# A change to a kernel

A Trainium2 kernel in raw Bass. Each change is traced through the code before it is run; then its result is given, and at the end why.

## The inputs

From the reference program:

~~~python
D_MODEL = 2048
BATCH = 1
SEQ = 256
DEPTH = 1
EPS = 1e-6
HALF_STEP = 0.5
MIX_WIDTH = D_MODEL
A_WIDTH = MIX_WIDTH // 2
A_HEAD_DIM = 128
A_HEADS = A_WIDTH // A_HEAD_DIM
A_CHUNK = 128
B_WIDTH = MIX_WIDTH - A_WIDTH
B_HEAD_DIM = 64
B_HEADS = B_WIDTH // B_HEAD_DIM
B_GROUPS = 2
B_STATE = 128
B_CONV = 4
B_CHUNK = 256
B_CONV_DIM = B_WIDTH + 2 * B_GROUPS * B_STATE
DT_MIN = 0.001
DT_MAX = 0.1
IN_PROJ_DIM = 2 * A_WIDTH + B_WIDTH + B_CONV_DIM + B_HEADS
D_FF = 5504
kernel_name = 'hybrid_gmlp_ssd_macaron_block'
~~~

The reference program's inputs, by name, type and shape:

~~~text
x: float32 [1, 256, 2048]
ffn1_norm_pre: float32 [1, 2048]
ffn1_norm_post: float32 [1, 2048]
ffn1_w_gate: float32 [1, 2048, 5504]
ffn1_w_up: float32 [1, 2048, 5504]
ffn1_w_down: float32 [1, 5504, 2048]
mix_norm_pre: float32 [1, 2048]
mix_norm_post: float32 [1, 2048]
w_in: float32 [1, 2048, 4624]
sgu_norm: float32 [1, 1024]
w_spatial: float32 [1, 8, 128, 128]
b_spatial: float32 [1, 8, 128]
conv_w: float32 [1, 4, 1536]
conv_b: float32 [1, 1536]
dt_bias: float32 [1, 16]
a_log: float32 [1, 16]
d_skip: float32 [1, 16]
ssm_norm: float32 [1, 1024]
w_out: float32 [1, 2048, 2048]
ffn2_norm_pre: float32 [1, 2048]
ffn2_norm_post: float32 [1, 2048]
ffn2_w_gate: float32 [1, 2048, 5504]
ffn2_w_up: float32 [1, 2048, 5504]
ffn2_w_down: float32 [1, 5504, 2048]
~~~

## The kernel

This version passes the check below. Parts that the changes do not touch are left out, as marked.

~~~python
import concourse.bass as bass
from concourse import mybir
from contextlib import ExitStack
F32 = mybir.dt.float32
F32R = mybir.dt.float32r
ACT = mybir.ActivationFunctionType
ALU = mybir.AluOpType
P = 128
EPS = 1e-6
RAW_SLOTS = 4
CHUNK = 16
def hybrid_block(nc, x_in, f1_pre, f1_post, f1_gate, f1_up, f1_down, mix_pre, mix_post, w_in,
                 sgu_norm, w_spatial, b_spatial, conv_w, conv_b, dt_bias, a_log, d_skip, ssm_norm,
                 w_out, f2_pre, f2_post, f2_gate, f2_up, f2_down, out):
    T, D = x_in.shape[1], x_in.shape[2]
    TT = T // P
    KD = D // P
    KF = f1_gate.shape[2] // P
    A_HEADS = w_spatial.shape[1]
    A_WIDTH = A_HEADS * P
    SSM_HEADS = dt_bias.shape[1]
    PAIRS = SSM_HEADS // 2
# ... lines 23 to 25 left out
    PAD = TAPS - 1
# ... lines 27 to 33 left out
    DOWN = [KF // 4 + (1 if c < KF % 4 else 0) for c in range(4)]
    DOWN_AT = [sum(DOWN[:c]) for c in range(4)]
    W_TILES = 1 + CONV_TILES + A_HEADS + PAIRS + A_HEADS
    n, t, first = 0, 0, {}
    for name, tiles, chunks in (("gate1", KF, 2 * KF), ("down1", KD, 4 * KD), ("proj", W_TILES, W_TILES),
                                ("wout", KD, KD), ("gate2", KF, 2 * KF), ("down2", KD, 4 * KD)):
        first[name] = (n, t)
# ... lines 41 to 85 left out
    with ctx:
        at = [(nc.sbuf_base + 31) // 32 * 32]
        def place(name, shape, dtype=F32, offset=None):
            size = 4
            for s in shape[1:]:
                size *= s
            if offset is None:
                offset = at[0]
                at[0] += (size + 31) // 32 * 32
            return nc.alloc_sbuf_tensor_at(name, shape, dtype, offset=offset)
        raw = place("raw", [P, RAW_SLOTS, CHUNK, P])
        high = place("high", [P, 2, CHUNK, P], F32R)
        low = place("low", [P, 2, CHUNK, P], F32R)
        x = place("x", [P, KD, T])
        xg = place("xg", [P, KD, 2 * T], F32R)
        y_at = at[0]
        y = place("y", [P, KD, T])
        low_half = place("low_half", [P, 2, T])
        gate_up = place("gate_up", [P, 2, T])
# ... lines 105 to 110 stand in the diff
        h = place("h", [P, KF, 2 * T], F32R)
        h_end = at[0]
        square_sum = gate_up[:, 0, :]
        squares = gate_up[:, 1, :]
        at[0] = h_at
# ... lines 116 to 125 stand in the diff
        at[0] = mixed_end
        x_rows = place("x_rows", [P, TT, B_WIDTH])
# ... lines 128 to 136 left out
        proj = place("proj", [P, 2, T])
# ... lines 138 to 161 left out
        x_nat = place("x_nat", [P, TT, D])
# ... lines 163 to 167 left out
        acc = [psum("acc0", [P, 2, 512]), psum("acc1", [P, 2, 512])]
        bank_turn = psum("bank_turn", [P, 512])
# ... lines 170 to 175 stand in the diff
        raw_loaded = [sem(f"raw_loaded{s}") for s in range(RAW_SLOTS)]
        high_ready, low_ready, high_used, low_used = (
            sem(s) for s in ("high_ready", "low_ready", "high_used", "low_used"))
        low_half_ready, acc_read = sem("low_half_ready"), sem("acc_read")
# ... lines 180 to 193 stand in the diff
        proj_ready, conv_started, conv_step, conv_act_ready = (
            sem(s) for s in ("proj_ready", "conv_started", "conv_step", "conv_act_ready"))
        turned, turn_read = sem("turned"), sem("turn_read")
        summed, sum_read = sem("summed"), sem("sum_read")
# ... lines 198 to 214 left out
        def at_least(eng, s, value):
            if not (isinstance(value, int) and value <= 0):
                eng.wait_ge(s, value)
        def f32(ap):
            return ap.bitcast(F32)
        def spread(ap, shape, *axes):
            for a in axes:
                ap = ap.unsqueeze(a)
            return ap.to_broadcast(shape)
        def param(name, index):
            c = column[name] + index
            return params[:, c:c + 1]
        def phase(name):
            n0, t0 = first[name]
            return n0, n0 % RAW_SLOTS, t0, t0 % 2
        PRE = {"gate1": 0, "proj": 1, "gate2": 2}
# ... lines 231 to 237 stand in the diff
                s %= RAW_SLOTS
                at_least(sp, low_ready, n - (RAW_SLOTS - 1))
                sp.dma_start(raw[:, s, 0:blocks, :], source).then_inc(raw_loaded[s], 16)
            def rows(w):
                return w[0].rearrange("(k p) f -> p k f", p=P)
            def gate_up_tile(n, s, gate, up, j):
                load(n, s, rows(gate)[:, :, bass.ds(j * P, P)], KD)
# ... lines 245 to 261 stand in the diff
                load(n0 + i, s0 + i, rows(w_in)[:, :, c:c + P], KD)
            n0, s0, _, _ = phase("wout")
            with sp.Fori(0, KD // 4) as i:
                for u in range(4):
                    load(i * 4 + (n0 + u), s0 + u, rows(w_out)[:, :, bass.ds(i * (4 * P) + u * P, P)], KD)
            ffn(*FFNS[1])
            out_rows = out[0].rearrange("(t p) d -> p t d", p=P)
            for g in range(4):
                cols = slice(g * 4 * P, (g + 1) * 4 * P)
# ... lines 271 to 276 left out
        def _(act):
            def split_high(n, s, blocks):
                s %= RAW_SLOTS
                act.wait_ge(raw_loaded[s], n * 4 + (16 - 4 * s))
                at_least(act, high_used, n - 1)
                at_least(act, low_ready, n - 1)
                act.activation(high[:, s % 2, 0:blocks, :], raw[:, s, 0:blocks, :],
                               ACT.Copy).then_inc(high_ready, 1)
            def take_low_half(n_end, t, parity, banks):
                act.wait_ge(low_used, n_end + 1)
# ... lines 287 to 345 stand in the diff
                with act.Fori(0, KD // 2 - 1) as i:
                    for u in range(2):
                        tile(i * 8 + (n0 + 4 * u), s0, i * 2 + (t0 + u), p0 + u, i * 2 + u,
# ... lines 349 to 356 stand in the diff
                act.dma_start(params_nat[c:c + rows, 0, :],
                              vector[0].rearrange("(j p) -> j p", p=P)).then_inc(params_loaded, 16)
            act.dma_start(params_nat[0:TAPS * CONV_TILES, 1, :],
# ... lines 360 to 373 stand in the diff
            act.dma_start(b_rows[:].rearrange("p h t -> p (h t)"),
                          b_spatial.rearrange("l h t -> l (h t)").to_broadcast([P, A_HEADS * P])
# ... lines 376 to 411 left out
            def mixer_job(kind, k):
# ... lines 413 to 434 left out
                elif kind == "group_norm":
# ... lines 436 to 438 left out
                    qs = slice(k * GROUP_PAIRS, (k + 1) * GROUP_PAIRS)
                    act.activation(mixed[:, PAIRS + k * GROUP_PAIRS:PAIRS + (k + 1) * GROUP_PAIRS, 0:T],
                                   x_conv[:, qs, :], ACT.Copy).then_inc(yb_high_ready, 1)
                elif kind == "gating":
# ... lines 443 to 465 stand in the diff
                               ACT.Copy).then_inc(out_copied_act, 1)
        @block.vector
        def _(dve):
            def split_low(n, s, blocks):
                s %= RAW_SLOTS
                dve.wait_ge(high_ready, n + 1)
# ... lines 472 to 486 stand in the diff
                dve.wait_ge(h_high_ready, f + 1)
                dve.tensor_tensor(h[:, bass.ds(j, 1), T:2 * T], total[:].unsqueeze(1),
                                  f32(h[:, bass.ds(j, 1), 0:T]), ALU.subtract).then_inc(h_ready, 1)
            def result_tile(t, parity, r):
                dve.wait_ge(low_half_ready, t + 1)
# ... lines 492 to 536 stand in the diff
                        tile(i * 8 + (n0 + 4 * u), s0, i * 2 + (t0 + u), p0 + u, i * 2 + (r0 + u),
# ... lines 538 to 559 stand in the diff
                for k in range(1, TAPS):
                    at_least(dve, conv_step, PAD * c + k - 1)
                    dve.scalar_tensor_tensor(conv[:], conv_in[:, c % 2, k:k + T],
                                             param("conv_w", k * CONV_TILES + c), conv[:], ALU.mult,
                                             ALU.add).then_inc(conv_step, 1)
# ... lines 565 to 569 left out
            def mixer_job(kind, k):
# ... lines 571 to 649 left out
                elif kind == "gating":
# ... lines 651 to 657 left out
                    dve.tensor_tensor(gated[:], gated[:], u_act[:, k % 2, :],
                                      ALU.mult).then_inc(ya_raw_ready, 1)
                    dve.wait_ge(ya_high_ready, k + 1)
# ... lines 661 to 682 stand in the diff
                                end_banks[(2 * g) % 4][:]).then_inc(out_copied, 1)
        @block.gpsimd
        def _(pool):
            pool.memset(params_nat[:], 0.0).then_inc(params_cleared, 1)
            pool.memset(ones[:], 1.0).then_inc(consts_ready, 1)
            pool.memset(ident[:], 0.0).then_inc(consts_ready, 1)
# ... lines 689 to 719 stand in the diff
            pool.memset(causal[:], 1.0).then_inc(masks_ready, 1)
# ... lines 721 to 723 left out
            pool.wait_ge(mixer_loaded, 6 * 16)
# ... lines 725 to 731 stand in the diff
                pool.tensor_tensor(x_conv[:, q, :], x_conv[:, q, :], z_gate[:, q % 2, :],
                                   ALU.mult).then_inc(y_gated, 1)
                pool.wait_ge(y_gated, q + 1)
                pool.tensor_tensor(y_square[:], x_conv[:, q, :], x_conv[:, q, :],
                                   ALU.mult).then_inc(y_square_ready, 1)
# ... lines 737 to 754 left out
            for i, (kind, k, _) in enumerate(PROJ):
                pool.wait_ge(acc_read, t0 + i + 1)
                if kind == "conv":
                    at_least(pool, conv_step, PAD * (k - 1))
                    to = conv_in[:, k % 2, PAD:PAD + T]
                else:
# ... lines 761 to 767 stand in the diff
                if i >= 1 and before == "v":
                    square_v(kb)
                for job, q in JOBS[i]:
                    if job == "diag":
# ... lines 772 to 774 left out
                        pool.tensor_tensor(diag[:], spread(ident[:], shape, 1, 1),
                                           spread(decay_sum[:, 2 * q:2 * q + 2, :], shape, 3),
                                           ALU.mult).then_inc(diag_ready, 1)
                        pool.wait_ge(turn_read, TURNS.index(("x_rows", q)) + 1)
                        for t in range(TT):
                            rows = x_rows[:, t, q * P:(q + 1) * P].rearrange("p (e d) -> p e d", e=2)
# ... lines 781 to 795 stand in the diff
                    if wait_for is not None:
                        wait_for(k0 + b)
# ... lines 798 to 842 stand in the diff
                    for c in range(4):
                        pe.wait_ge(h_ready, which * KF + DOWN_AT[c] + DOWN[c])
                        chunk(n + c, s0 + c, DOWN[c], h, DOWN_AT[c], acc[parity % 2][:, 0, :],
                              c == 0, c == 3)
# ... lines 847 to 853 stand in the diff
            pe.wait_ge(params_loaded, 16 * (len(PARAM_ROWS) + 1))
# ... lines 855 to 872 stand in the diff
                at_least(pe, turn_read, n)
# ... lines 874 to 879 left out
            def mixer_job(kind, k):
# ... lines 881 to 932 left out
                elif kind == "v_norm":
                    sum_begins(job)
                    pe.wait_ge(v_sum_ready, A_HEADS)
                    for t in range(TT):
                        last = pe.matmul(bank_sum[:, t:t + 1], v_sum[:, t * P:(t + 1) * P], ones[:, 0:1],
# ... lines 938 to 944 left out
                elif kind == "gating":
                    sum_begins(job)
                    pe.wait_ge(v_rows_ready, TT)
                    for c in range(TT):
                        last = pe.matmul(bank_sum[:, c * P:(c + 1) * P], v_rows[:, c, k * P:(k + 1) * P],
# ... lines 950 to 961 stand in the diff
            order = list(range(A_HEADS, KD)) + list(range(A_HEADS))
            def mixed_ready(k):
                if k == order[0]:
# ... lines 965 to 967 left out
            with pe.Fori(0, KD // 4) as i:
                for u in range(4):
# ... lines 970 to 981 stand in the diff
                        pe.wait_ge((out_copied, out_copied_act)[t], g - 1)
                    for k in range(4):
                        last = transpose(end_banks[n % 4][:, k * P:(k + 1) * P],
# ... lines 985 to 1005 left out
~~~

## The check

Each version is built for the chip and then run in the instruction-level simulator with its race detector on. The run must end, and the outputs must be finite and agree with the reference within bounds. A version can fail by a data race, a semaphore race, a deadlock, NaN or inf, wrong values, a read of memory that it has not written, or a refusal by the build. The simulator fills memory that was never written with NaN and refuses most reads of bytes that still belong to an earlier tile. The race detector takes semaphore waits and drains, with what follows from them, as order. Queue order serves between TensorE's matmuls and transposes, except in the row-tile case below; on another engine it does not order a compute instruction's write after an earlier compute instruction's read, whatever the distance. It also counts as data races, when nothing orders them, two engines on one PSUM bank and 32-partition quadrant, reads included; two matmuls from different row tiles of one tiling mode into one bank and quadrant; and two Pool instructions in which different Q7 cores both read or both write the same 16 partitions, the cores being counted from each operand's start partition. A wait on an engine's compute instruction covers its earlier compute instructions. Most reads of SBUF or PSUM bytes last written under another tensor's name are refused, padding included.

## Change 1, to the kernel above

~~~diff
--- before.py
+++ after.py
@@ -105,6 +105,7 @@
         total = place("total", [P, T])
         pre_scale = place("pre_scale", [P, T])
         ident = place("ident", [P, P])
+        root_table_scratch = place("root_table_scratch", [P, 1])
         ones = place("ones", [P, P])
         params = place("params", [P, PARAMS])
         h_at = at[0]
@@ -116,10 +117,10 @@
         mixed = place("mixed", [P, KD, 2 * T], F32R)
         mixed_end = at[0]
         at[0] = h_at
-        post_scale = place("post_scale", [P, T])
-        variance = place("variance", [P, T])
-        squares4 = place("squares4", [P, 4, T])
-        square_sum4 = place("square_sum4", [P, 4, T])
+        x_squares = place("x_squares", [P, KD, T])
+        token_inverse = place("token_inverse", [P, TT])
+        token_scale = place("token_scale", [P, TT])
+        scale_diag = place("scale_diag", [P, TT, P])
         w_rows = place("w_rows", [P, A_HEADS, P])
         causal = place("causal", [P, P])
         assert at[0] <= mixed_end
@@ -170,6 +171,7 @@
         bank_decay = psum("bank_decay", [P, 512])
         bank_mix = psum("bank_mix", [P, 512])
         bank_sum = psum("bank_sum", [P, 512])
+        bank_spread = bank_mix
         end_banks = [bank_turn, bank_decay, bank_mix, bank_sum]
         def sem(name):
             return ctx.enter_context(nc.semaphore(name))
@@ -180,14 +182,18 @@
         scaled_ready, silu_ready, product_ready, h_high_ready, h_ready = (
             sem(s) for s in ("scaled_ready", "silu_ready", "product_ready", "h_high_ready", "h_ready"))
         squares_ready, square_sum_ready = sem("squares_ready"), sem("square_sum_ready")
-        row_sums, variance_ready, inverse_ready, scale_ready = (
-            sem(s) for s in ("row_sums", "variance_ready", "inverse_ready", "scale_ready"))
-        y_scaled, x_ready, x_half_ready = sem("y_scaled"), sem("x_ready"), sem("x_half_ready")
+        row_sums, variance_ready, inverse_ready, root_ready, diag_made, scale_spread = (
+            sem(s) for s in ("row_sums", "variance_ready", "inverse_ready", "root_ready", "diag_made",
+                             "scale_spread"))
+        pre_scale_ready = sem("pre_scale_ready")
+        y_ready, y_scaled, x_ready = sem("y_ready"), sem("y_scaled"), sem("x_ready")
         xg_high_ready, xg_ready = sem("xg_high_ready"), sem("xg_ready")
-        squares4_ready, square_sum4_ready = sem("squares4_ready"), sem("square_sum4_ready")
+        x_squares_ready, last_squares_ready, x_square_sum_ready = (
+            sem(s) for s in ("x_squares_ready", "last_squares_ready", "x_square_sum_ready"))
         consts_ready, x_loaded, params_cleared, params_loaded, params_turned, params_ready = (
             sem(s) for s in ("consts_ready", "x_loaded", "params_cleared", "params_loaded",
                              "params_turned", "params_ready"))
+        root_table = sem("root_table")
         x_turned, out_turned, out_copied, out_copied_act, stored = (
             sem(s) for s in ("x_turned", "out_turned", "out_copied", "out_copied_act", "stored"))
         mixer_loaded, masks_ready, w_masked = sem("mixer_loaded"), sem("masks_ready"), sem("w_masked")
@@ -231,7 +237,12 @@
         FFNS = [("gate1", "down1", f1_gate, f1_up, f1_down), ("gate2", "down2", f2_gate, f2_up, f2_down)]
         POST = [("down1", "f1_post", 0.25), ("wout", "mix_post", 1.0), ("down2", "f2_post", 0.25)]
         GAIN = ["f1_pre", "mix_pre", "f2_pre"]
-        PAIR_ROUNDS = KF // 2
+        PAIR_ROUNDS = (KF - 2) // 2
+        REST = list(range(1 + 2 * PAIR_ROUNDS, KF))
+        GROUP = 2
+        X_GROUPS = KD // GROUP
+        def x_tiles(g):
+            return slice(GROUP * g, GROUP * (g + 1))
         @block.sync
         def _(sp):
             def load(n, s, source, blocks):
@@ -245,17 +256,22 @@
                 load(n + 1, s + 1, rows(up)[:, :, bass.ds(j * P, P)], KD)
             def ffn(gate_phase, down_phase, gate, up, down):
                 n0, s0, _, _ = phase(gate_phase)
-                for u in range(2):
-                    gate_up_tile(n0 + 2 * u, s0 + 2 * u, gate, up, u)
+                for j in range(3):
+                    gate_up_tile(n0 + 2 * j, s0 + 2 * j, gate, up, j)
                 with sp.Fori(1, PAIR_ROUNDS) as i:
-                    for u in range(2):
+                    for u in (1, 2):
                         gate_up_tile(i * 4 + (n0 + 2 * u), s0 + 2 * u, gate, up, i * 2 + u)
-                gate_up_tile(n0 + 2 * (KF - 1), s0 + 2 * (KF - 1), gate, up, KF - 1)
+                for j in REST:
+                    gate_up_tile(n0 + 2 * j, s0 + 2 * j, gate, up, j)
                 n0, s0, _, _ = phase(down_phase)
                 with sp.Fori(0, KD) as d:
                     for c in range(4):
                         load(d * 4 + (n0 + c), s0 + c,
                              rows(down)[:, DOWN_AT[c]:DOWN_AT[c] + DOWN[c], bass.ds(d * P, P)], DOWN[c])
+            for q in range(4):
+                cols = slice(q * (D // 4), (q + 1) * (D // 4))
+                sp.dma_start(x_nat[:, :, cols], x_in[0].rearrange("(t p) d -> p t d", p=P)[:, :, cols]
+                             ).then_inc(x_loaded, 16)
             ffn(*FFNS[0])
             n0, s0, _, _ = phase("proj")
             for i, (_, _, c) in enumerate(PROJ):
@@ -287,59 +303,70 @@
                 at_least(act, acc_read, t)
                 act.activation(low_half[:, 0:banks, :], acc[parity % 2][:, 0:banks, T:2 * T],
                                ACT.Copy).then_inc(low_half_ready, 1)
-            def hidden_tile(n, s, t, parity, j, f, blocks):
+            def hidden_tile(n, s, t, parity, j, f, blocks, norm=None):
                 split_high(n + 2, s + 2, blocks[0])
                 take_low_half(n + 1, t, parity, 2)
                 split_high(n + 3, s + 3, blocks[1])
+                if norm is not None:
+                    root(2 * norm, 1.0)
                 act.wait_ge(scaled_ready, f + 1)
                 act.activation(gate_up[:, 0, :], gate_up[:, 0, :], ACT.Silu).then_inc(silu_ready, 1)
                 act.wait_ge(product_ready, f + 1)
                 act.activation(h[:, bass.ds(j, 1), 0:T], total[:].unsqueeze(1),
                                ACT.Copy).then_inc(h_high_ready, 1)
-            def result_tile(n_end, t, parity, d, r, gain, split):
+            def result_tile(n_end, t, parity, d, r, gain, split, norm=None):
+                if norm is not None:
+                    b, scale = norm
+                    act.activation(root_table_scratch[:], ones[:, 0:1], ACT.Sqrt).then_inc(root_table, 1)
+                    act.wait_ge(root_table, b + 1)
                 take_low_half(n_end, t, parity, 1)
-                if split is not None:
+                if norm is None and split is not None:
                     split_high(*split)
                 act.wait_ge(acc_read, t + 1)
-                act.activation(y[:, bass.ds(d, 1), :], total[:].unsqueeze(1), ACT.Copy,
-                               scale=gain(d))
                 at_least(act, square_sum_ready, r)
                 act.activation(squares, total[:], ACT.Square).then_inc(squares_ready, 1)
-            def root(m, scale, to):
+                if norm is not None:
+                    root(2 * b + 1, scale)
+                act.activation(y[:, bass.ds(d, 1), :], total[:].unsqueeze(1), ACT.Copy,
+                               scale=gain(d)).then_inc(y_ready, 1)
+                if norm is not None and split is not None:
+                    split_high(*split)
+            def root(m, scale):
                 act.wait_ge(inverse_ready, m + 1)
-                act.activation(to, variance[:], ACT.Sqrt, scale=scale).then_inc(scale_ready, 1)
+                act.activation(token_scale[:], token_inverse[:], ACT.Sqrt, scale=scale).then_inc(root_ready, 1)
             def pre_norm(p):
-                for g in range(4):
-                    act.wait_ge(x_ready, 4 * p + g + 1)
-                    if p == 0:
-                        act.wait_ge(x_half_ready, g + 1)
-                    for k in range(4 * g, 4 * g + 4):
+                for g in range(X_GROUPS):
+                    act.wait_ge(x_ready, X_GROUPS * p + g + 1)
+                    for k in range(GROUP * g, GROUP * (g + 1)):
                         act.activation(xg[:, k, 0:T], x[:, k, :], ACT.Copy,
                                        scale=param(GAIN[p], k)).then_inc(xg_high_ready, 1)
-                    at_least(act, square_sum4_ready, 4 * p + g)
-                    act.activation(squares4[:], x[:, 4 * g:4 * g + 4, :],
-                                   ACT.Square).then_inc(squares4_ready, 1)
-                root(2 * p, 1.0, pre_scale[:])
+                    if 0 < g:
+                        act.activation(x_squares[:, x_tiles(g - 1), :], x[:, x_tiles(g - 1), :],
+                                       ACT.Square).then_inc(x_squares_ready, 1)
             def ffn(which, gate_phase, down_phase, post_name):
                 n0, s0, t0, p0 = phase(gate_phase)
-                pre_norm(PRE[gate_phase])
+                p = PRE[gate_phase]
+                pre_norm(p)
+                hidden_tile(n0, s0, t0, p0, 0, which * KF, [CHUNK, CHUNK], norm=p)
                 with act.Fori(0, PAIR_ROUNDS) as i:
-                    for u in range(2):
+                    for u in (1, 2):
                         hidden_tile(i * 4 + (n0 + 2 * u), s0 + 2 * u, i * 2 + (t0 + u), p0 + u,
                                     i * 2 + u, i * 2 + (which * KF + u), [CHUNK, CHUNK])
-                j = KF - 1
-                hidden_tile(n0 + 2 * j, s0 + 2 * j, t0 + j, p0 + j, j, which * KF + j, DOWN[0:2])
+                for j in REST:
+                    hidden_tile(n0 + 2 * j, s0 + 2 * j, t0 + j, p0 + j, j, which * KF + j,
+                                [CHUNK, CHUNK] if j < KF - 1 else DOWN[0:2])
                 down(which, down_phase, post_name)
             def down(which, down_phase, post_name):
                 n0, s0, t0, p0 = phase(down_phase)
-                r0 = 2 * which * KD
-                def tile(n, s, t, parity, d, r, gain, after):
+                b = 2 * which
+                r0 = b * (KD - 1)
+                def tile(n, s, t, parity, d, r, gain, after, norm=None):
                     split_high(n + 2, s + 2, DOWN[2])
                     split_high(n + 3, s + 3, DOWN[3])
                     if after is not None:
                         split_high(n + 4, s + 4, after[0])
                     result_tile(n + 3, t, parity, d, r, gain,
-                                None if after is None else (n + 5, s + 5, after[1]))
+                                None if after is None else (n + 5, s + 5, after[1]), norm)
                 def gain_at(d):
                     c = column[post_name]
                     return params[:, bass.ds(d + c, 1)]
@@ -349,8 +376,8 @@
                              i * 2 + (r0 + u), gain_at, DOWN[0:2])
                 for d in (KD - 2, KD - 1):
                     after = DOWN[0:2] if d < KD - 1 else None if which == 1 else [CHUNK, CHUNK]
-                    tile(n0 + 4 * d, s0, t0 + d, p0 + d, d, r0 + d, gain_at, after)
-            act.dma_start(x_nat[:], x_in[0].rearrange("(t p) d -> p t d", p=P)).then_inc(x_loaded, 16)
+                    tile(n0 + 4 * d, s0, t0 + d, p0 + d, d, r0 + d, gain_at, after,
+                         (b, POST[b][2]) if d == KD - 1 else None)
             act.wait_ge(params_cleared, 1)
             for name, vector in PARAM_ROWS:
                 c, rows = column[name], vector.shape[1] // P
@@ -360,14 +387,8 @@
                           conv_w[0].rearrange("k (j p) -> (k j) p", p=P)).then_inc(params_loaded, 16)
             split_high(0, 0, CHUNK)
             split_high(1, 1, CHUNK)
-            for g in range(4):
-                act.wait_ge(x_turned, 2 * g + 2)
-                act.activation(x[:, 4 * g:4 * g + 4, P:2 * P],
-                               end_banks[(2 * g + 1) % 4][:].rearrange("p (k t) -> p k t", k=4),
-                               ACT.Copy).then_inc(x_half_ready, 1)
             act.wait_ge(params_ready, 1)
             ffn(0, "gate1", "down1", "f1_post")
-            root(1, POST[0][2], post_scale[:])
             pre_norm(1)
             n0, s0, t0, p0 = phase("proj")
             act.dma_start(w_rows[:], w_spatial[0].rearrange("h t s -> t h s")).then_inc(mixer_loaded, 16)
@@ -443,23 +464,31 @@
                     act.wait_ge(ya_raw_ready, k + 1)
                     act.activation(mixed[:, k, 0:T], gated[:], ACT.Copy).then_inc(ya_high_ready, 1)
             for i in range(W_TILES):
+                if i == 0:
+                    split_high(n0 + 2, s0 + 2, CHUNK)
                 take_low_half(n0 + i, t0 + i, p0 + i, 1)
                 if i >= 1 and PROJ[i - 1][0] == "conv":
                     conv_silu(PROJ[i - 1][1])
-                split_high(n0 + i + 2, s0 + i + 2, CHUNK)
+                if i > 0:
+                    split_high(n0 + i + 2, s0 + i + 2, CHUNK)
+                else:
+                    root(2, 1.0)
                 activate(i)
                 for job in JOBS[i]:
                     mixer_job(*job)
             n0, s0, t0, p0 = phase("wout")
             c = column["mix_post"]
-            with act.Fori(0, KD // 4) as i:
+            def out_tile(n, s, t, parity, d, r, norm=None):
+                result_tile(n, t, parity, d, r, lambda d: params[:, bass.ds(d + c, 1)],
+                            (n + 2, s + 2, CHUNK), norm)
+            with act.Fori(0, KD // 4 - 1) as i:
                 for u in range(4):
-                    result_tile(i * 4 + (n0 + u), i * 4 + (t0 + u), p0 + u, i * 4 + u, i * 4 + (KD + u),
-                                lambda d: params[:, bass.ds(d + c, 1)],
-                                (i * 4 + (n0 + u + 2), s0 + u + 2, CHUNK))
-            root(3, POST[1][2], post_scale[:])
+                    out_tile(i * 4 + (n0 + u), s0 + u, i * 4 + (t0 + u), p0 + u, i * 4 + u,
+                             i * 4 + (KD - 1 + u))
+            for d in range(KD - 4, KD):
+                out_tile(n0 + d, s0 + d, t0 + d, p0 + d, d, KD - 1 + d,
+                         (1, POST[1][2]) if d == KD - 1 else None)
             ffn(1, "gate2", "down2", "f2_post")
-            root(5, POST[2][2], post_scale[:])
             for g in range(4):
                 act.wait_ge(out_turned, 2 * g + 2)
                 act.activation(out_nat[:, 1, g * 512:(g + 1) * 512], end_banks[(2 * g + 1) % 4][:],
@@ -472,15 +501,20 @@
                 at_least(dve, low_used, n - 1)
                 dve.tensor_tensor(low[:, s % 2, 0:blocks, :], raw[:, s, 0:blocks, :],
                                   f32(high[:, s % 2, 0:blocks, :]), ALU.subtract).then_inc(low_ready, 1)
-            def hidden_tile(n, s, t, parity, j, f, blocks):
+            def hidden_tile(n, s, t, parity, j, f, blocks, norm=None):
                 split_low(n + 2, s + 2, blocks[0])
                 dve.wait_ge(low_half_ready, t + 1)
                 dve.tensor_tensor(gate_up[:], acc[parity % 2][:, :, 0:T], low_half[:],
                                   ALU.add).then_inc(acc_read, 1)
+                if norm is not None:
+                    scale_diagonal(2 * norm)
+                    split_low(n + 3, s + 3, blocks[1])
+                    take_pre_scale(norm)
                 dve.wait_ge(acc_read, t + 1)
                 dve.tensor_tensor(gate_up[:], gate_up[:], spread(pre_scale[:], [P, 2, T], 1),
                                   ALU.mult).then_inc(scaled_ready, 1)
-                split_low(n + 3, s + 3, blocks[1])
+                if norm is None:
+                    split_low(n + 3, s + 3, blocks[1])
                 dve.wait_ge(silu_ready, f + 1)
                 dve.tensor_tensor(total[:], gate_up[:, 0, :], gate_up[:, 1, :],
                                   ALU.mult).then_inc(product_ready, 1)
@@ -492,45 +526,78 @@
                 at_least(dve, squares_ready, r)
                 dve.tensor_tensor(total[:], acc[parity % 2][:, 0, 0:T], low_half[:, 0, :],
                                   ALU.add).then_inc(acc_read, 1)
-            def inverse(m):
+            def scale_diagonal(m):
                 dve.wait_ge(row_sums, m + 1)
-                dve.tensor_scalar(variance[:], bank_sum[:, 0:T], 1.0 / D, EPS, ALU.mult,
+                dve.tensor_scalar(token_inverse[:], bank_sum[:, 0:TT], 1.0 / D, EPS, ALU.mult,
                                   ALU.add).then_inc(variance_ready, 1)
                 dve.wait_ge(variance_ready, m + 1)
-                dve.reciprocal(variance[:], variance[:]).then_inc(inverse_ready, 1)
+                dve.reciprocal(token_inverse[:], token_inverse[:]).then_inc(inverse_ready, 1)
+                dve.wait_ge(root_ready, m + 1)
+                for t in range(TT):
+                    last = dve.tensor_scalar(scale_diag[:, t, :], ident[:], token_scale[:, t:t + 1], None,
+                                             ALU.mult)
+                last.then_inc(diag_made, 1)
+            def take_pre_scale(p):
+                dve.wait_ge(scale_spread, 2 * p + 1)
+                dve.tensor_copy(pre_scale[:], bank_spread[:, 0:T]).then_inc(pre_scale_ready, 1)
+                dve.wait_ge(pre_scale_ready, p + 1)
+            def scale_y(b, g):
+                ys = y[:, x_tiles(g), :]
+                dve.tensor_tensor(ys, ys, spread(bank_spread[:, 0:T], [P, GROUP, T], 1),
+                                  ALU.mult).then_inc(y_scaled, 1)
             def post_norm(b):
-                inverse(2 * b + 1)
-                dve.wait_ge(scale_ready, 2 * b + 2)
-                for g in range(4):
-                    ys = y[:, 4 * g:4 * g + 4, :]
-                    dve.tensor_tensor(ys, ys, spread(post_scale[:], [P, 4, T], 1),
-                                      ALU.mult).then_inc(y_scaled, 1)
-            def pre_norm(p):
-                for k in range(KD):
+                scale_diagonal(2 * b + 1)
+                dve.wait_ge(scale_spread, 2 * b + 2)
+                dve.wait_ge(y_ready, KD * (b + 1))
+            def x_low(p, g):
+                for k in range(GROUP * g, GROUP * (g + 1)):
                     dve.wait_ge(xg_high_ready, KD * p + k + 1)
                     dve.scalar_tensor_tensor(xg[:, k, T:2 * T], x[:, k, :], param(GAIN[p], k),
                                              f32(xg[:, k, 0:T]), ALU.mult,
                                              ALU.subtract).then_inc(xg_ready, 1)
-                inverse(2 * p)
-                dve.wait_ge(scale_ready, 2 * p + 1)
+            def add_squares(p):
+                for c in range(1, 4):
+                    if c < 3:
+                        dve.wait_ge(x_squares_ready, (X_GROUPS - 1) * p + 2 * c + 2)
+                    else:
+                        dve.wait_ge(x_squares_ready, (X_GROUPS - 1) * (p + 1))
+                        dve.wait_ge(last_squares_ready, p + 1)
+                    if c > 1:
+                        dve.wait_ge(x_square_sum_ready, 3 * p + c - 1)
+                    dve.tensor_tensor(x_squares[:, 0:4, :], x_squares[:, 0:4, :],
+                                      x_squares[:, 4 * c:4 * c + 4, :], ALU.add
+                                      ).then_inc(x_square_sum_ready, 1)
+            AHEAD = 3
+            def update(b):
+                post_norm(b)
+                for g in range(AHEAD):
+                    scale_y(b, g)
+                n, s = (first["proj"], first["gate2"])[b][0] + 1, (first["proj"], first["gate2"])[b][0] + 1
+                split_low(n, s, CHUNK)
+                for g in range(X_GROUPS):
+                    x_low(b + 1, g)
+                    if g + AHEAD < X_GROUPS:
+                        scale_y(b, g + AHEAD)
+                add_squares(b + 1)
             def ffn(which, gate_phase, down_phase):
                 n0, s0, t0, p0 = phase(gate_phase)
-                pre_norm(PRE[gate_phase])
+                hidden_tile(n0, s0, t0, p0, 0, which * KF, [CHUNK, CHUNK], norm=PRE[gate_phase])
                 with dve.Fori(0, PAIR_ROUNDS) as i:
-                    for u in range(2):
+                    for u in (1, 2):
                         hidden_tile(i * 4 + (n0 + 2 * u), s0 + 2 * u, i * 2 + (t0 + u), p0 + u,
                                     i * 2 + u, i * 2 + (which * KF + u), [CHUNK, CHUNK])
-                j = KF - 1
-                hidden_tile(n0 + 2 * j, s0 + 2 * j, t0 + j, p0 + j, j, which * KF + j, DOWN[0:2])
+                for j in REST:
+                    hidden_tile(n0 + 2 * j, s0 + 2 * j, t0 + j, p0 + j, j, which * KF + j,
+                                [CHUNK, CHUNK] if j < KF - 1 else DOWN[0:2])
                 n0, s0, t0, p0 = phase(down_phase)
                 r0 = 2 * which * KD
-                def tile(n, s, t, parity, r, after):
+                def tile(n, s, t, parity, r, after, last=False):
                     split_low(n + 2, s + 2, DOWN[2])
                     split_low(n + 3, s + 3, DOWN[3])
                     if after is not None:
                         split_low(n + 4, s + 4, after[0])
                     result_tile(t, parity, r)
-                    if after is not None:
+                    if after is not None and not last:
                         split_low(n + 5, s + 5, after[1])
                 with dve.Fori(0, KD // 2 - 1) as i:
                     for u in range(2):
@@ -538,22 +605,27 @@
                              DOWN[0:2])
                 for d in (KD - 2, KD - 1):
                     after = DOWN[0:2] if d < KD - 1 else None if which == 1 else [CHUNK, CHUNK]
-                    tile(n0 + 4 * d, s0, t0 + d, p0 + d, r0 + d, after)
-                post_norm(2 * which)
+                    tile(n0 + 4 * d, s0, t0 + d, p0 + d, r0 + d, after, d == KD - 1)
             split_low(0, 0, CHUNK)
             split_low(1, 1, CHUNK)
             dve.wait_ge(params_turned, 1)
             dve.tensor_copy(params[:, 0:FIRST_ROWS], bank_sum[:, 0:FIRST_ROWS])
             dve.tensor_copy(params[:, FIRST_ROWS:PARAMS],
                             bank_sum[:, P:P + PARAMS - FIRST_ROWS]).then_inc(params_ready, 1)
-            for g in range(4):
-                dve.wait_ge(x_turned, 2 * g + 1)
-                dve.tensor_copy(x[:, 4 * g:4 * g + 4, 0:P],
-                                end_banks[(2 * g) % 4][:].rearrange("p (k t) -> p k t", k=4)
+            for g in range(X_GROUPS):
+                dve.wait_ge(x_turned, g + 1)
+                dve.tensor_copy(x[:, x_tiles(g), :],
+                                end_banks[g % 4][:].rearrange("p (k t) -> p k t", k=GROUP)
                                 ).then_inc(x_ready, 1)
-            dve.wait_ge(params_ready, 1)
+                if g == 0:
+                    dve.wait_ge(params_ready, 1)
+                dve.wait_ge(x_ready, g + 1)
+                if g > 0:
+                    x_low(0, g - 1)
+            x_low(0, X_GROUPS - 1)
+            add_squares(0)
             ffn(0, "gate1", "down1")
-            pre_norm(1)
+            update(0)
             n0, s0, t0, p0 = phase("proj")
             def conv_taps(c):
                 dve.wait_ge(conv_started, c + 1)
@@ -661,22 +733,35 @@
                     dve.tensor_tensor(mixed[:, k, T:2 * T], gated[:], f32(mixed[:, k, 0:T]),
                                       ALU.subtract).then_inc(ya_ready, 1)
             for i, (kind, k, _) in enumerate(PROJ):
+                if i == 0:
+                    split_low(n0 + 2, s0 + 2, CHUNK)
                 dve.wait_ge(low_half_ready, t0 + i + 1)
-                at_least(dve, proj_ready, i)
-                dve.tensor_tensor(total[:], acc[(p0 + i) % 2][:, 0, 0:T], low_half[:, 0, :],
+                at_least(dve, proj_ready, i - 1)
+                dve.tensor_tensor(gate_up[:, i % 2, :], acc[(p0 + i) % 2][:, 0, 0:T], low_half[:, 0, :],
                                   ALU.add).then_inc(acc_read, 1)
-                split_low(n0 + i + 2, s0 + i + 2, CHUNK)
+                if i > 0:
+                    split_low(n0 + i + 2, s0 + i + 2, CHUNK)
+                else:
+                    scale_diagonal(2)
+                    take_pre_scale(1)
                 if kind == "conv":
                     conv_taps(k)
                 for job in JOBS[i]:
                     mixer_job(*job)
             n0, s0, t0, p0 = phase("wout")
-            with dve.Fori(0, KD // 4) as i:
+            with dve.Fori(0, KD // 4 - 1) as i:
                 for u in range(4):
                     result_tile(i * 4 + (t0 + u), p0 + u, i * 4 + (KD + u))
                     split_low(i * 4 + (n0 + u + 2), s0 + u + 2, CHUNK)
-            post_norm(1)
+            for d in range(KD - 4, KD):
+                result_tile(t0 + d, p0 + d, KD + d)
+                if d < KD - 1:
+                    split_low(n0 + d + 2, s0 + d + 2, CHUNK)
+            update(1)
             ffn(1, "gate2", "down2")
+            post_norm(2)
+            for g in range(X_GROUPS):
+                scale_y(2, g)
             for g in range(4):
                 dve.wait_ge(out_turned, 2 * g + 1)
                 dve.tensor_copy(out_nat[:, 0, g * 512:(g + 1) * 512],
@@ -689,31 +774,27 @@
             pool.wait_ge(consts_ready, 2)
             pool.affine_select(out=ident[:], in_=ident[:], pattern=[[-1, P]], compare_op=ALU.not_equal,
                                fill=1.0, base=0, channel_multiplier=1).then_inc(consts_ready, 1)
-            def sum_squares4(p):
-                for g in range(4):
-                    pool.wait_ge(squares4_ready, 4 * p + g + 1)
-                    if g == 0:
-                        pool.tensor_copy(square_sum4[:], squares4[:]).then_inc(square_sum4_ready, 1)
-                    else:
-                        pool.wait_ge(square_sum4_ready, 4 * p + g)
-                        pool.tensor_tensor(square_sum4[:], square_sum4[:], squares4[:],
-                                           ALU.add).then_inc(square_sum4_ready, 1)
             def sum_squares(b):
                 pool.wait_ge(squares_ready, b * KD + 1)
                 pool.tensor_copy(square_sum, squares).then_inc(square_sum_ready, 1)
-                with pool.Fori(1, KD) as d:
+                with pool.Fori(1, KD - 1) as d:
                     pool.wait_ge(squares_ready, d + (b * KD + 1))
-                    pool.wait_ge(square_sum_ready, d + b * KD)
+                    pool.wait_ge(square_sum_ready, d + b * (KD - 1))
                     pool.tensor_tensor(square_sum, square_sum, squares, ALU.add).then_inc(square_sum_ready, 1)
-            def add_residual(b, g):
-                pool.wait_ge(y_scaled, 4 * b + g + 1)
-                xs = x[:, 4 * g:4 * g + 4, :]
-                pool.tensor_tensor(xs, xs, y[:, 4 * g:4 * g + 4, :], ALU.add).then_inc(x_ready, 1)
-            sum_squares4(0)
+            def add_residual(b):
+                for g in range(X_GROUPS):
+                    pool.wait_ge(y_scaled, X_GROUPS * b + g + 1)
+                    xs = x[:, x_tiles(g), :]
+                    pool.tensor_tensor(xs, xs, y[:, x_tiles(g), :], ALU.add).then_inc(x_ready, 1)
+            def last_squares(p):
+                pool.wait_ge(x_ready, X_GROUPS * (p + 1))
+                xs = x[:, x_tiles(X_GROUPS - 1), :]
+                pool.tensor_tensor(x_squares[:, x_tiles(X_GROUPS - 1), :], xs, xs,
+                                   ALU.mult).then_inc(last_squares_ready, 1)
+            last_squares(0)
             sum_squares(0)
-            for g in range(4):
-                add_residual(0, g)
-            sum_squares4(1)
+            add_residual(0)
+            last_squares(1)
             n0, s0, t0, p0 = phase("proj")
             pool.wait_ge(row_sums, 3)
             pool.memset(conv_in[:, :, 0:PAD], 0.0).then_inc(masks_ready, 1)
@@ -725,7 +806,7 @@
             pool.affine_select(out=w_rows[:], in_=w_rows[:], pattern=[[0, A_HEADS], [-1, P]],
                                compare_op=ALU.is_ge, fill=0.0, base=0,
                                channel_multiplier=1).then_inc(w_masked, 1)
-            pool.wait_ge(scale_ready, 3)
+            pool.wait_ge(pre_scale_ready, 2)
             def gate_y(q):
                 pool.wait_ge(z_ready, q + 1)
                 pool.wait_ge(ssm_read, q + 1)
@@ -761,7 +842,7 @@
                     if i >= 2 and PROJ[i - 2][0] in ACTIVATED:
                         pool.wait_ge(ACTIVATED[PROJ[i - 2][0]], PROJ[i - 2][1] + 1)
                     to = proj[:, i % 2, :]
-                pool.tensor_tensor(to, total[:], pre_scale[:], ALU.mult).then_inc(proj_ready, 1)
+                pool.tensor_tensor(to, gate_up[:, i % 2, :], pre_scale[:], ALU.mult).then_inc(proj_ready, 1)
                 before, kb, _ = PROJ[i - 1]
                 if i >= 1 and before == "z":
                     gate_y(kb)
@@ -781,15 +862,14 @@
                             pool.tensor_tensor(rows, rows, spread(dt[:, 2 * q:2 * q + 2, t], [P, 2, 64], 2),
                                                ALU.mult).then_inc(x_dt_ready, 1)
             sum_squares(1)
-            for g in range(4):
-                add_residual(1, g)
-            sum_squares4(2)
+            add_residual(1)
+            last_squares(2)
             sum_squares(2)
-            for g in range(4):
-                add_residual(2, g)
+            add_residual(2)
         @block.tensor
         def _(pe):
-            def chunk(n, s, blocks, moving, k0, bank, start, stop, order=None, wait_for=None):
+            def chunk(n, s, blocks, moving, k0, bank, start, stop, order=None, wait_for=None,
+                      between=None):
                 order = order or list(range(blocks))
                 pe.wait_ge(high_ready, n + 1)
                 for b in order:
@@ -798,45 +878,71 @@
                     last = pe.matmul(bank, high[:, s % 2, b, :], moving[:, k0 + b, :],
                                      start=start and b == order[0], stop=False)
                 last.then_inc(high_used, 1)
+                if between is not None:
+                    between()
                 pe.wait_ge(low_ready, n + 1)
                 for b in order:
                     last = pe.matmul(bank[:, 0:T], low[:, s % 2, b, :], moving[:, k0 + b, 0:T],
                                      start=False, stop=stop and b == order[-1])
                 last.then_inc(low_used, 1)
-            def post_sums(b):
-                pe.wait_ge(square_sum_ready, KD * (b + 1))
+            def first_chunks(n, s, p, banks):
+                pe.wait_ge(high_ready, n + 2)
+                pe.wait_ge(low_ready, n + 2)
+                for k in range(KD):
+                    pe.wait_ge(xg_ready, KD * p + k + 1)
+                    ends = k == KD - 1
+                    for c in range(2):
+                        last = pe.matmul(banks[c], high[:, (s + c) % 2, k, :], xg[:, k, :],
+                                         start=(k == 0), stop=False)
+                        if ends:
+                            last.then_inc(high_used, 1)
+                    for c in range(2):
+                        last = pe.matmul(banks[c][:, 0:T], low[:, (s + c) % 2, k, :], xg[:, k, 0:T],
+                                         start=False, stop=ends)
+                        if ends:
+                            last.then_inc(low_used, 1)
+            def token_sums(sources):
+                for t in range(TT):
+                    for source in sources:
+                        last = pe.matmul(bank_sum[:, t:t + 1], source[:, t * P:(t + 1) * P], ones[:, 0:1],
+                                         start=source is sources[0], stop=source is sources[-1])
+                last.then_inc(row_sums, 1)
+            def spread_scale(m):
+                pe.wait_ge(diag_made, m + 1)
+                pe.matmul(bank_spread[:, 0:T], ones[:], scale_diag[:].rearrange("p t l -> p (t l)"),
+                          start=True, stop=True).then_inc(scale_spread, 1)
+            def post_norm(b):
+                pe.wait_ge(square_sum_ready, (KD - 1) * (b + 1))
                 pe.wait_ge(variance_ready, 2 * b + 1)
                 if b == 1:
                     pe.wait_ge(sum_read, len(SUMS))
-                pe.matmul(bank_sum[:, 0:T], ones[:], square_sum, start=True, stop=True).then_inc(row_sums, 1)
+                pe.wait_ge(squares_ready, KD * (b + 1))
+                token_sums([square_sum, squares])
+                spread_scale(2 * b + 1)
             def pre_sums(p):
-                pe.wait_ge(square_sum4_ready, 4 * (p + 1))
-                if p == 0:
-                    pe.wait_ge(x_half_ready, 4)
-                else:
-                    pe.wait_ge(variance_ready, 2 * p)
-                for k in range(4):
-                    last = pe.matmul(bank_sum[:, 0:T], ones[:], square_sum4[:, k, :], start=(k == 0),
-                                     stop=(k == 3))
-                last.then_inc(row_sums, 1)
-            def hidden_tile(n, s, t, parity, wait_for=None, after_gate=None):
+                pe.wait_ge(x_square_sum_ready, 3 * (p + 1))
+                at_least(pe, variance_ready, 2 * p)
+                token_sums([x_squares[:, k, :] for k in range(4)])
+            def hidden_tile(n, s, t, parity, norm=None):
                 at_least(pe, acc_read, t - 1)
                 bank = acc[parity % 2]
-                chunk(n, s, KD, xg, 0, bank[:, 0, :], True, True, wait_for=wait_for)
-                if after_gate is not None:
-                    after_gate()
+                chunk(n, s, KD, xg, 0, bank[:, 0, :], True, True,
+                      between=None if norm is None else lambda: pre_sums(norm))
+                if norm is not None:
+                    spread_scale(2 * norm)
                 chunk(n + 1, s + 1, KD, xg, 0, bank[:, 1, :], True, True)
             def ffn(which, gate_phase, down_phase):
                 n0, s0, t0, p0 = phase(gate_phase)
                 p = PRE[gate_phase]
-                hidden_tile(n0, s0, t0, p0, lambda k: pe.wait_ge(xg_ready, KD * p + k + 1),
-                            lambda: pre_sums(p))
-                hidden_tile(n0 + 2, s0 + 2, t0 + 1, p0 + 1)
+                at_least(pe, acc_read, t0 - 1)
+                first_chunks(n0, s0, p, [acc[p0][:, 0, :], acc[p0][:, 1, :]])
+                hidden_tile(n0 + 2, s0 + 2, t0 + 1, p0 + 1, norm=p)
+                hidden_tile(n0 + 4, s0 + 4, t0 + 2, p0 + 2)
                 with pe.Fori(1, PAIR_ROUNDS) as i:
-                    for u in range(2):
+                    for u in (1, 2):
                         hidden_tile(i * 4 + (n0 + 2 * u), s0 + 2 * u, i * 2 + (t0 + u), p0 + u)
-                j = KF - 1
-                hidden_tile(n0 + 2 * j, s0 + 2 * j, t0 + j, p0 + j)
+                for j in REST:
+                    hidden_tile(n0 + 2 * j, s0 + 2 * j, t0 + j, p0 + j)
                 n0, s0, t0, p0 = phase(down_phase)
                 def tile(n, t, parity):
                     at_least(pe, acc_read, t - 1)
@@ -847,7 +953,7 @@
                 with pe.Fori(0, KD // 2) as i:
                     for u in range(2):
                         tile(i * 8 + (n0 + 4 * u), i * 2 + (t0 + u), p0 + u)
-                post_sums(2 * which)
+                post_norm(2 * which)
             def transpose(to, source):
                 return pe.transpose(to, source, ident[:])
             pe.wait_ge(consts_ready, 3)
@@ -855,18 +961,17 @@
             for r in range(2):
                 last = transpose(bank_sum[:, r * P:(r + 1) * P], params_nat[:, r, :])
             last.then_inc(params_turned, 1)
-            pe.wait_ge(x_loaded, 16)
-            for g in range(4):
-                for t in range(TT):
-                    n = 2 * g + t
-                    if n == 3:
-                        pe.wait_ge(params_ready, 1)
-                    if n >= 4:
-                        pe.wait_ge((x_ready, x_half_ready)[t], g - 1)
-                    for k in range(4):
-                        last = transpose(end_banks[n % 4][:, k * P:(k + 1) * P],
-                                         x_nat[:, t, (4 * g + k) * P:(4 * g + k + 1) * P])
-                    last.then_inc(x_turned, 1)
+            for g in range(X_GROUPS):
+                if g % 2 == 0:
+                    pe.wait_ge(x_loaded, 16 * (g // 2 + 1))
+                if g == 3:
+                    pe.wait_ge(params_ready, 1)
+                at_least(pe, x_ready, g - 3)
+                for k in range(GROUP):
+                    for t in range(TT):
+                        last = transpose(end_banks[g % 4][:, k * T + t * P:k * T + (t + 1) * P],
+                                         x_nat[:, t, (GROUP * g + k) * P:(GROUP * g + k + 1) * P])
+                last.then_inc(x_turned, 1)
             ffn(0, "gate1", "down1")
             def turn_begins(job):
                 n = TURNS.index(job)
@@ -950,12 +1055,15 @@
                                          w_cols[:, k, :], start=True, stop=True)
                     last.then_inc(summed, 1)
             n0, s0, t0, p0 = phase("proj")
+            pe.wait_ge(acc_read, t0)
+            first_chunks(n0, s0, 1, [acc[p0][:, 0, :], acc[(p0 + 1) % 2][:, 0, :]])
             for i in range(W_TILES):
-                at_least(pe, acc_read, t0 + i - 1)
-                chunk(n0 + i, s0 + i, KD, xg, 0, acc[(p0 + i) % 2][:, 0, :], True, True,
-                      wait_for=(lambda k: pe.wait_ge(xg_ready, KD + k + 1)) if i == 0 else None)
-                if i == 0:
-                    pre_sums(1)
+                if i > 1:
+                    at_least(pe, acc_read, t0 + i - 1)
+                    chunk(n0 + i, s0 + i, KD, xg, 0, acc[(p0 + i) % 2][:, 0, :], True, True,
+                          between=(lambda: pre_sums(1)) if i == 2 else None)
+                    if i == 2:
+                        spread_scale(2)
                 for job in JOBS[i]:
                     mixer_job(*job)
             n0, s0, t0, p0 = phase("wout")
@@ -970,12 +1078,14 @@
                     at_least(pe, acc_read, i * 4 + (t0 + u - 1))
                     chunk(i * 4 + (n0 + u), s0 + u, KD, mixed, 0, acc[(p0 + u) % 2][:, 0, :], True, True,
                           order=order, wait_for=mixed_ready)
-            post_sums(1)
+            post_norm(1)
             ffn(1, "gate2", "down2")
             for g in range(4):
-                pe.wait_ge(x_ready, 12 + g + 1)
+                pe.wait_ge(x_ready, 3 * X_GROUPS + 2 * (g + 1))
                 for t in range(TT):
                     n = 2 * g + t
+                    if n == 2:
+                        pe.wait_ge(y_scaled, 3 * X_GROUPS)
                     if n == 3:
                         pe.wait_ge(variance_ready, 6)
                     if n >= 4:
~~~

### Trace

1. Hunks in order.
- Placement: `root_table_scratch` is added. `x_squares`, `token_inverse`, `token_scale` and `scale_diag` replace four tiles at `h_at`, so `w_rows` and `causal` shift.
- PSUM: `bank_spread` aliases `bank_mix`.
- Semaphores: the norm set changes; `y_ready`, `root_table` and others are new.
- Constants: `PAIR_ROUNDS`, `REST`, `GROUP`, `X_GROUPS`.
- SP: tile loops are re-split, and `x_nat` loads as four DMAs on `x_loaded`.
- ACT: roots move into tiles, `y` is written after the squares, and `pre_norm` works by pairs.
- DVE: diagonal scale, `update`, pairwise x copies; proj now goes through `gate_up`.
- Pool: the sum stops at KD-1, plus `last_squares`.
- PE: `first_chunks`, `token_sums`, `spread_scale`, regrouped x transposes, new waits.

2. Tile counts. KF = 43, so `PAIR_ROUNDS` = 20 and REST = [41, 42]. SP does 0..2, then i = 1..19 with u = 1,2 gives 3..40, then 41 and 42. ACT and DVE do 0, then i = 0..19 gives 1..40, then REST. PE does 0, 1, 2, then 3..40, then REST. All four agree.

3. Space at `h_at`: 16384 + 32 + 32 + 1024 + 4096 + 512 = 22080 bytes, against `mixed` at 32768. It fits. `x_squares` covers h tiles 0 to 7, and `scale_diag` lies in tile 8.

4. Does `h` tile 0 overwrite `x_squares` too early? ACT writes it after `product_ready`, which follows `take_pre_scale`, which waits on `scale_spread`. PE issues that after `pre_sums`, so the reads are over. In the other direction, DVE writes `token_inverse` after `row_sums` 2, which PE raises behind every down matmul. Closed.

5. `w_rows` now spans bytes 17472 to 21568 and `causal` 21568 to 22080, which is `mixed` tiles 8 to 10. Group norm 0 writes the high half of those tiles (`PAIRS + k * GROUP_PAIRS`, k = 0). Formerly the two tensors lay under tiles 5 to 7. Whether their last reads precede that write depends on lines left out, so no finding rests here.

6. Does DVE overwrite `total` before ACT copies it to `y`? ACT now raises `squares_ready` before the `y` activation, so `at_least(dve, squares_ready, r)` no longer covers that read. But DVE's `result_tile` starts with `dve.wait_ge(low_half_ready, t + 1)`. ACT raises that in the next tile, behind the `y` write, and the wait covers ACT's earlier instructions. After the last tile `dve.wait_ge(y_ready, KD * (b + 1))` covers it. Closed.

7. Square sums. Pool increments once and then for d = 1..14, so 15 per phase. ACT's r is 15b + d; at d = 15 it waits for 15(b+1), so Pool has finished with tile 14's squares. Pool's loop waits for `d + b * (KD - 1)`. PE waits for 15(b+1) and `squares_ready` 16(b+1) before it sums both sources. The counts hold.

8. `add_squares`: seven ACT increments per phase. c = 1 waits for 7p + 4 (groups 0 to 3), c = 2 for 7p + 6, c = 3 for 7(p+1) plus Pool's group 7. The in-place chain waits on 3p + c - 1. PE waits for 3(p+1). Closed.

9. First gate tile. `first_chunks` needs `high_ready` 2 and `low_ready` 2, given by the two initial splits. PE then runs chunk 2's high part and `pre_sums`. DVE has done `split_low(2)` before `scale_diagonal`; ACT reaches `root(0)` after `split_high(3)`, whose waits include `high_used` 2 and `low_ready` 2. `spread_scale(0)` follows before chunk 3. No cycle.

10. Proj. ACT and DVE handle chunk n0+2 before the root, and PE does `pre_sums(1)` at i = 2. `acc_read` t0+1 comes before the diagonal wait. PE does run `JOBS[0]` and `JOBS[1]` before `pre_sums(1)`; a job there that needs `pre_scale`, or Pool work behind `row_sums` 3, would deadlock. `JOBS` is left out, so this stays open. The new proj write waits for `proj_ready` i-1, so tile i-2, which used the same `gate_up` half, has been read.

11. Banks. `token_sums` starts column 1 only after column 0's group has ended, and the Trainium skill's page "PSUM — Partial Sum Buffer" says `first_mm` clears bits and not data, so column 0 stays. `bank_mix` is last read in `update` by `scale_y`, ahead of DVE's next `diag_made`. At the end, n = 2 waits for `y_scaled` 24. The final `x_ready` waits are 24 + 2(g+1), reaching 32 = 8 + 3·8. Closed.

12. `root_table` goes 1, 2, 3 with b = 0, 1, 2. `update` splits proj chunk 1 and gate2 chunk 1, matching the skipped `split_low` in the last tiles. Closed.

13. x load. SP issues, for q = 0..3, `sp.dma_start(x_nat[:, :, cols], ...).then_inc(x_loaded, 16)` with no wait between them. All four can be in flight on one semaphore. PE reads with `if g % 2 == 0: pe.wait_ge(x_loaded, 16 * (g // 2 + 1))`: g = 0 waits for 16, g = 2 for 32, g = 4 for 48, g = 6 for 64.

14. Does 16 mean that quarter 0 has landed? The Trainium skill's page "DMA: Bandwidth & Descriptors" says a DMA adds to its semaphore per SDMA engine as each finishes, that completion is not FIFO per issuing engine, and that two DMAs in flight on one semaphore can let the earlier wait pass on the later one's increments. For example, 10 from quarter 0 plus 6 from quarter 1 gives 16 while part of quarter 0 is missing. PE would then transpose `x_nat[:, t, 0:P]` from unfilled bytes.

15. Is there another order that saves it? Sharing the SP queue gives none by the same page. The other printed waits before g = 0, `consts_ready` 3 and `params_loaded`, concern other transfers. Only the wait for 64, at g = 6, is a total that one set of increments alone can meet; 16, 32 and 48 are ambiguous. The old code had one DMA and one wait for 16. `params_loaded` sums all its DMAs in one wait, and `raw_loaded` is reused only after its slot was consumed, so neither shares this fault.

16. Weighing. The partial `x_loaded` waits come at the very start and are met on every schedule, since nothing holds the second DMA behind the first. Different increments can meet one wait, which is a semaphore race rather than merely late data. The open points of steps 5 and 10 come later and rest on unseen lines. The forecast is a semaphore race on `x_loaded`.

Verdict before the run: it fails with a semaphore race (chance of passing: 15 in 100).

### Result

The version failed with a semaphore race.

~~~text
SemaphoreRace: PE (I-3569) waits for semaphore $133 x_loaded >= 16, which can be met by SP (I-116) (incremented it to 16) and also by SP (I-119) (incremented it to 64): on hardware the wait may pass after either.
~~~

## Trying a fix

Steps 13 to 15 found this fault. Semaphore $133 is `x_loaded`; I-3569 is PE's wait for 16 at g = 0, I-116 the SP quarter bringing it to 16, I-119 the one reaching 64. Each quarter needs its own semaphore; one wait for 64 would lose the split.

~~~diff
--- before.py
+++ after.py
@@ -191,7 +191,8 @@
         x_squares_ready, last_squares_ready, x_square_sum_ready = (
             sem(s) for s in ("x_squares_ready", "last_squares_ready", "x_square_sum_ready"))
-        consts_ready, x_loaded, params_cleared, params_loaded, params_turned, params_ready = (
-            sem(s) for s in ("consts_ready", "x_loaded", "params_cleared", "params_loaded",
+        consts_ready, params_cleared, params_loaded, params_turned, params_ready = (
+            sem(s) for s in ("consts_ready", "params_cleared", "params_loaded",
                              "params_turned", "params_ready"))
+        x_loaded = [sem(f"x_loaded{q}") for q in range(4)]
         root_table = sem("root_table")
         x_turned, out_turned, out_copied, out_copied_act, stored = (
@@ -272,5 +273,5 @@
                 cols = slice(q * (D // 4), (q + 1) * (D // 4))
                 sp.dma_start(x_nat[:, :, cols], x_in[0].rearrange("(t p) d -> p t d", p=P)[:, :, cols]
-                             ).then_inc(x_loaded, 16)
+                             ).then_inc(x_loaded[q], 16)
             ffn(*FFNS[0])
             n0, s0, _, _ = phase("proj")
@@ -964,5 +965,5 @@
             for g in range(X_GROUPS):
                 if g % 2 == 0:
-                    pe.wait_ge(x_loaded, 16 * (g // 2 + 1))
+                    pe.wait_ge(x_loaded[g // 2], 16)
                 if g == 3:
                     pe.wait_ge(params_ready, 1)
~~~

Each quarter holds four 128-column blocks, which are x groups 2q and 2q + 1, so `x_loaded[g // 2]` at 16 covers just what PE transposes. Only one DMA raises each semaphore. Three more semaphores are needed. The first race may have hidden others: the open points of steps 5 and 10, the moved `causal` and `w_rows` and the jobs before `pre_sums(1)`, rest on lines left out and keep the chance moderate. Chance of passing: 62 in 100.

The patched version passed the check.

The run confirms that one semaphore per quarter ends the race and that nothing else in the patched version fails the check; it was not run on a chip. The patch cures the fault: each wait for 16 counts a single DMA. It adds no order between the quarters, and the load stays split, so all four can still be in flight. It costs three more semaphores.

## Why change 1 failed

For a wait for at least a count, an increment that it did not count is safe when it is ordered after the wait or after the increments that were counted. The later quarters' increments were ordered after neither. Before the change one DMA alone raised the semaphore, so 16 had one meaning.

The fault would be real on a chip: PE could transpose columns of `x_nat` not yet filled. The Trainium skill's page "DMA: Bandwidth & Descriptors" reports stale data seen on trn2 from such sharing. This kernel on a chip: not run.

The trace in hindsight. The forecast was right. Steps 13 and 14 decided it, with the waits of 16, 32, 48 and 64 and the 10 plus 6 example; step 15 looked for another order and found none. One detail in step 15 is wrong: `consts_ready` 3 counts Pool's writes of `ones` and `ident`, not a transfer; its conclusion stands. Steps 5 and 10 left doubts on left-out lines: the last reads of `w_rows` and `causal` before `mixed` is written, and jobs ahead of `pre_sums(1)`. The failing run settles neither; the patched version passed with those parts unchanged, which closes both for the check.

To carry over. When several DMAs raise one semaphore and a consumer waits for part of the total, check that each increment the wait does not count is ordered after the wait or after the increments it counts. Where the DMAs can be in flight together, give each part that is waited for its own semaphore, or wait for the full total.
